# A change to a kernel

A Trainium2 kernel in Tile. Each change is traced through the code before it is run; then its result is given, and at the end why.

## The inputs

From the reference program:

~~~python
D_MODEL = 1024
BATCH = 1
SEQ = 2048
DEPTH = 1
CHUNK = 64
EPS = 1e-6
GDN_HEADS = 4
GDN_DK = 128
GDN_DV = 128
GDN_CONV = 4
GDN_QK = GDN_HEADS * GDN_DK
GDN_W = GDN_HEADS * GDN_DV
MLSTM_HEADS = 4
MLSTM_DH = 64
MLSTM_CONV = 4
MLSTM_W = MLSTM_HEADS * MLSTM_DH
S5_GROUPS = 16
S5_GROUP_CH = 16
S5_STATE = 64
S5_W = S5_GROUPS * S5_GROUP_CH
D_MIX = GDN_W + MLSTM_W + S5_W
D_FF = 2816
FFN_CONV = 3
IN_SPLITS = (GDN_QK, GDN_QK, GDN_W, GDN_W, GDN_HEADS, GDN_HEADS,
             MLSTM_W, MLSTM_W, MLSTM_W, MLSTM_W, MLSTM_HEADS, MLSTM_HEADS,
             S5_W)
D_IN = sum(IN_SPLITS)
kernel_name = 'hybrid_gdn_mlstm_s5_parallel_heads'
_first_inputs = setup_inputs
_narrow_inputs = setup_inputs
~~~

The reference program's inputs, by name, type and shape:

~~~text
x: float32 [1, 2048, 1024]
norm1_w: float32 [1, 1024]
w_in: float32 [1, 1024, 3344]
gdn_conv_w: float32 [1, 4, 1536]
gdn_a_log: float32 [1, 4]
gdn_dt_bias: float32 [1, 4]
gdn_norm_w: float32 [1, 128]
mlstm_conv_w: float32 [1, 4, 512]
mlstm_i_bias: float32 [1, 4]
mlstm_f_bias: float32 [1, 4]
mlstm_norm_w: float32 [1, 64]
s5_lam_re: float32 [1, 16, 64]
s5_lam_im: float32 [1, 16, 64]
s5_log_step: float32 [1, 16, 64]
s5_b_re: float32 [1, 16, 64, 16]
s5_b_im: float32 [1, 16, 64, 16]
s5_c_re: float32 [1, 16, 16, 64]
s5_c_im: float32 [1, 16, 16, 64]
s5_d: float32 [1, 256]
s5_w_glu: float32 [1, 256, 256]
w_out: float32 [1, 1024, 1024]
norm2_w: float32 [1, 1024]
w_up: float32 [1, 1024, 5632]
ffn_conv_w: float32 [1, 3, 5632]
ffn_conv_b: float32 [1, 5632]
w_down: float32 [1, 2816, 1024]
final_norm_w: float32 [1024]
~~~

## The kernel

This version passes the check below. Parts that the changes do not touch are left out, as marked.

~~~python
from contextlib import ExitStack
import concourse.bass as bass
import concourse.tile as tile
from concourse import mybir
from concourse._compat import with_exitstack
F32 = mybir.dt.float32
F32R = mybir.dt.float32r
I32 = mybir.dt.int32
AF = mybir.ActivationFunctionType
ALU = mybir.AluOpType
AX = mybir.AxisListType
SB = bass.MemoryType.SB
PSUM = bass.MemoryType.PSUM
DRAM = bass.MemoryType.DRAM
P = 128
L = 2048
DM = 1024
KD = DM // P
BT = 512
NB = L // BT
NCB = BT // P
H = 4
DFF = 2816
MF = DFF // P
HALF = 1024
EPS = 1e-6
CAP = -1000.0
MAGIC = 12582912.0
NM = 6
LEAD = 4.0
ORDER = ("0123abcdm", "01a2bmc3d", "01ab2m3cd", "01am23bcd")
Q_BUFS, Z_BUFS = 4, 4
C_ID, C_TRI, C_CAPT, C_CAPD, C_MASK, C_UP = 0, 1, 2, 3, 4, 5
C_N = C_UP + 3
def f32(ap):
    return ap.bitcast(F32)
class Clock:
    SEM = 0.26
    DRAIN = {"T": 0.0, "V": 0.12, "A": 0.2, "G": 0.1, "S": 0.0}
    TABLES = {AF.Exp: 1, AF.Silu: 2, AF.Sigmoid: 3, AF.Gelu: 4}
    def __init__(self):
        self.free = {e: 0.0 for e in ("T", "V", "A", "G", "S", "dge", "dma")}
        self.wr, self.rd, self.table, self.slots = {}, {}, None, {}
        self.cold = 0.0
    def size(self, ap):
        n = 1
        for d in ap.shape[1:]:
            n *= d
        return n
# ... lines 50 to 66 left out
    ALL = ((0, 1 << 40),)
    def span(self, ap):
        if ap.space != SB:
            return ap.tensor.name, self.ALL
        dims = sorted((s, n) for s, n in ap.ap[1:] if n > 1 and s)
        size = 1
        while dims and (dims[0][0] <= size or len(dims) > 1 or dims[0][1] > 4):
            s, n = dims.pop(0)
            size += (n - 1) * s
        lo = ap.offset % ap.ap[0][0]
        s, n = dims[0] if dims else (0, 1)
        return ap.tensor.name, tuple((lo + i * s, lo + i * s + size) for i in range(n))
    def after(self, log, span, own, other):
        name, rs = span
        t = 0.0
        for k, (end, by) in log.get(name, {}).items():
            if any(a < hi and lo < b for a, b in k for lo, hi in rs):
                t = max(t, end + own.get(by, other))
        return t
    def note(self, e, op, args, kw):
# ... lines 87 to 114 left out
        for name, rs in outs:
# ... lines 116 to 119 left out
            self.wr[name][rs] = (end, e)
    def last(self, name):
        return max([0.0] + [v[0] for log in (self.wr, self.rd) for v in log.get(name, {}).values()])
    def tile(self, key, bufs, t):
        q = self.slots.setdefault(key, [])
        if len(q) >= bufs:
            self.rd[t.tensor.name] = {self.ALL: (self.last(q[-bufs]), None)}
        q.append(t.tensor.name)
    def slot(self, tag, bufs):
        q = self.slots.get(tag, [])
        return self.last(q[-bufs]) + self.SEM if len(q) >= bufs else 0.0
    def written(self, ap):
        return self.after(self.wr, self.span(ap), {"T": 0.0}, self.SEM)
class Engine:
    def __init__(self, clock, key, eng):
        self.clock, self.key, self.eng = clock, key, eng
    def __getattr__(self, op):
        f = getattr(self.eng, op)
        def call(*args, **kw):
            self.clock.note(self.key, op, args, kw)
            return f(*args, **kw)
        return call
class Pool:
    def __init__(self, clock, pool, name):
        self.clock, self.pool, self.name = clock, pool, name
    def tile(self, shape, dtype, **kw):
        t = self.pool.tile(shape, dtype, **kw)
        if "tag" in kw:
            self.clock.tile(kw["tag"], kw.get("bufs", 1), t)
        return t
class Side:
    def __init__(self, gen):
        self.gen, self.needs = gen, ()
class Hybrid:
    def __init__(self, ctx, tc, ins, cst, out, dbg=None):
        self.ctx, self.tc, self.nc = ctx, tc, tc.nc
        self.ins, self.cst_d, self.out = ins, cst, out
        self.dbg = dbg or {}
        self.clock = Clock()
        self.V, self.A, self.G, self.T, self.S = (
            Engine(self.clock, k, e) for k, e in zip("VAGTS", (tc.nc.vector, tc.nc.scalar, tc.nc.gpsimd,
                                                               tc.nc.tensor, tc.nc.sync)))
    def pool(self, name, side=None, space=None, ctx=None):
        kw = {}
        if side is not None:
            kw["side"] = side
        if space is not None:
            kw["space"] = space
        else:
            kw["reuse_waits"] = "tile"
        p = (ctx or self.ctx).enter_context(self.tc.tile_pool(name=name, bufs=1, **kw))
        return Pool(self.clock, p, "ps" if space == PSUM else name)
    def rsqrt(self, y, x, t):
        V = self.V
        V.tensor_scalar(out=y.bitcast(I32), in0=x.bitcast(I32), scalar1=1, scalar2=None,
                        op0=ALU.logical_shift_right)
        V.tensor_scalar(out=y.bitcast(I32), in0=y.bitcast(I32), scalar1=-1, scalar2=0x5F3759DF,
                        op0=ALU.mult, op1=ALU.add)
        for _ in range(3):
            V.tensor_tensor(out=t, in0=y, in1=y, op=ALU.mult)
            V.scalar_tensor_tensor(out=t, in0=t, scalar=-0.5, in1=x, op0=ALU.mult, op1=ALU.mult)
            V.scalar_tensor_tensor(out=y, in0=t, scalar=1.5, in1=y, op0=ALU.add, op1=ALU.mult)
    def exp(self, y, x, n, r, q, i):
        V = self.V
        V.tensor_scalar(out=y, in0=x, scalar1=-88.0, scalar2=88.0, op0=ALU.max, op1=ALU.min)
        V.tensor_scalar(out=n, in0=y, scalar1=1.4426950408889634, scalar2=MAGIC, op0=ALU.mult, op1=ALU.add)
        V.tensor_scalar(out=n, in0=n, scalar1=MAGIC, scalar2=None, op0=ALU.subtract)
        V.scalar_tensor_tensor(out=r, in0=n, scalar=-0.693359375, in1=y, op0=ALU.mult, op1=ALU.add)
        V.scalar_tensor_tensor(out=r, in0=n, scalar=2.12194440e-4, in1=r, op0=ALU.mult, op1=ALU.add)
        V.tensor_scalar(out=q, in0=r, scalar1=1.0 / 5040, scalar2=None, op0=ALU.mult)
        for c in (1.0 / 720, 1.0 / 120, 1.0 / 24, 1.0 / 6, 0.5, 1.0):
            V.scalar_tensor_tensor(out=q, in0=q, scalar=c, in1=r, op0=ALU.add, op1=ALU.mult)
        V.tensor_scalar(out=i, in0=n, scalar1=127.0, scalar2=8388608.0, op0=ALU.add, op1=ALU.mult)
        V.scalar_tensor_tensor(out=y, in0=q, scalar=1.0, in1=i.bitcast(F32), op0=ALU.add, op1=ALU.mult)
    def setup(self):
        nc, ins, V, A, S = self.nc, self.ins, self.V, self.A, self.S
        cp = self.const = self.pool("const")
        self.dram = self.pool("dram", space=DRAM)
        self.pctx = ExitStack()
        self.ps = self.pool("ps", space=PSUM, ctx=self.pctx)
        self.ident = cp.tile([P, P], F32, name="ident")
        S.dma_start(out=self.ident, in_=self.cst_d[C_ID])
    def params(self):
        nc, ins, V, A, S, cp = self.nc, self.ins, self.V, self.A, self.S, self.const
        rows = cp.tile([P, P], F32, name="rows", tag="rows", bufs=1)
# ... lines 205 to 213 left out
        for _ in range(2):
            self.w_load()
        cst = self.tp.tile([P, C_N - 1, P], F32, name="cst")
# ... lines 217 to 220 left out
        par = self.par = cp.tile([P, P], F32, name="par")
        tp = self.ps.tile([P, 512], F32, tag="sd", bufs=3, name="tp")
        self.T.transpose(out=tp[:, 0:P], in_=rows, identity=self.ident)
        A.activation(out=par, in_=tp[:, 0:P], func=AF.Copy)
        self.n1w = [par[:, k:k + 1] for k in range(8)]
        self.n2w = [par[:, 8 + k:9 + k] for k in range(8)]
        self.gcw = [[par[:, 16 + t * 12 + i:17 + t * 12 + i] for t in range(4)] for i in range(12)]
# ... lines 228 to 231 left out
        self.gb = cp.tile([P, 16], F32, name="gb")
        self.sg = cp.tile([P, 16], F32, name="sg")
        self.na = cp.tile([P, 4], F32, name="na")
# ... lines 235 to 240 left out
        self.al = cp.tile([P, 4], F32, name="al")
        S.dma_start(out=self.al, in_=ins["gdn_a_log"].to_broadcast([P, 4]))
        self.y_d = self.dram.tile([DM, L], F32, name="y_d")
        self.u_d = self.dram.tile([256, 8, 256], F32, name="u_d")
        self.ys_d = self.dram.tile([256, 8, 256], F32, name="ys_d")
        self.x2_d = self.dram.tile([L, DM], F32, name="x2_d")
        self.h2_d = self.dram.tile([KD, P, HALF], F32, name="h2_d")
        self.inj_d, self.toep_d, self.ca_d = [self.dram.tile([P, 16, P], F32, name=nm)
                                              for nm in ("inj_d", "toep_d", "ca_d")]
        self.r8, self.c8, self.s8 = [cp.tile([P, 16], F32, name=nm) for nm in ("r8", "c8", "s8")]
        self.rot_d = self.dram.tile([P, 16, 64], F32, name="rot_d")
        self.s5c = cp.tile([P, 16], F32, name="s5c")
        V.memset(self.s5c, 0.0)
        self.ss2 = cp.tile([P, L // P, 2], F32, name="ss2")
        self.fpar = cp.tile([P, 4, 44], F32, name="fpar")
        self.gr_d = [self.dram.tile([16, P], F32, name=f"gr{b}") for b in range(NB)]
        self.cr_d = [self.dram.tile([16, P], F32, name=f"cr{b}") for b in range(NB)]
    def ffn_params(self):
        T, A, S, ins = self.T, self.A, self.S, self.ins
        yield 30.0
        for j in range(4):
            r = self.const.tile([P, P], F32, tag="rows", bufs=1, name="rows")
            src = ins["ffn_conv_w"][0, j] if j < 3 else ins["ffn_conv_b"][0]
            self.V.memset(r, 0.0)
            S.dma_start(out=r[0:44, :], in_=src.rearrange("(i p) -> i p", p=P))
            yield r, "sd"
            ps = self.ps.tile([P, 512], F32, tag="sd", bufs=3, name="psr")
            T.transpose(out=ps[:, 0:P], in_=r, identity=self.ident)
            A.activation(out=self.fpar[:, j, :], in_=ps[:, 0:44], func=AF.Copy)
    def split(self, hi, lo, w):
        self.A.activation(out=hi, in_=w, func=AF.Copy)
        self.G.tensor_tensor(out=lo, in0=w, in1=f32(hi), op=ALU.subtract)
    def mm(self, out, part, start, stop):
        lh, ll, rh, rl = part
        self.T.matmul(out=out, lhsT=lh, rhs=rh, start=start, stop=False)
        self.T.matmul(out=out, lhsT=lh, rhs=rl, start=False, stop=False)
        self.T.matmul(out=out, lhsT=ll, rhs=rh, start=False, stop=stop)
    def mm3(self, out, parts):
        for k, part in enumerate(parts):
            self.mm(out, part, k == 0, k == len(parts) - 1)
            yield ()
    def phase_a_pools(self):
        rt = "right"
        self.rctx, self.lctx = ExitStack(), ExitStack()
        self.hp = self.pool("hp", side=rt, ctx=self.rctx)
        self.wp = self.pool("wp", side=rt, ctx=self.rctx)
        self.cv = self.pool("cv", side=rt, ctx=self.rctx)
# ... lines 288 to 292 left out
        w_in = self.w_in = self.ins["w_in"][0]
        self.w_order = [c for b in range(NB) for _, _, c in self.ops_a(b)]
        self.w_raw, self.w_rdy = [], []
        self.w_next = 0
        self.ones = self.tp.tile([P, P], F32, name="ones")
        self.V.memset(self.ones, 1.0)
        self.halo, self.hcon, self.htmp = [self.cv.tile([P, 16, 3], F32, name=nm) for nm in ("halo", "hcon", "htmp")]
        self.htap = self.cv.tile([P, 3, 16], F32, name="htap")
        self.Sst = [self.gp.tile([P, P], F32, tag=f"S{h}", bufs=2, name="S") for h in range(H)]
        for t in self.Sst:
            self.V.memset(t, 0.0)
    def x_pool(self):
        self.xctx = ExitStack()
        self.xp = self.pool("xp", side="right", ctx=self.xctx)
    def mlstm_pool(self):
        self.mp = self.pool("mp", ctx=self.lctx)
        self.Cst = self.mp.tile([P, 2, 65], F32, name="Cst")
        self.V.memset(self.Cst, 0.0)
        self.mst = self.mp.tile([P, 4], F32, name="mst", tag="mst", bufs=2)
        self.V.memset(self.mst, 0.0)
        self.ve = self.mp.tile([P, H, 65], F32, name="ve")
        self.V.memset(self.ve[:, :, 64:65], 1.0)
        self.qz = self.mp.tile([P, 2, 2, BT], F32, name="qz")
        self.G.memset(self.qz, 0.0)
    def w_load(self):
        if self.w_next >= len(self.w_order):
            return
        c = self.w_order[self.w_next]
        self.w_next += 1
        t = self.wp.tile([P, KD, P], F32, tag="wr", bufs=2, name="wr")
        if c is None:
            self.G.memset(t, 0.0)
            for j, c0 in enumerate((2048, 3080)):
                self.S.dma_start(out=t[:, :, 8 * j:8 * j + 8],
                                 in_=self.w_in[:, c0:c0 + 8].rearrange("(k p) c -> p k c", p=P))
        else:
            self.S.dma_start(out=t, in_=self.w_in[:, c:c + P].rearrange("(k p) c -> p k c", p=P))
        self.w_raw.append(t)
    def w_split(self):
        while self.w_raw:
            yield self.w_raw[0], lambda: len(self.w_rdy) < 2, "wh", "wl"
            w = self.w_raw.pop(0)
            hi = self.wp.tile([P, KD, P], F32R, tag="wh", bufs=3, name="wh")
            lo = self.wp.tile([P, KD, P], F32R, tag="wl", bufs=3, name="wl")
            self.split(hi, lo, w)
            self.w_rdy.append((hi, lo))
            self.w_load()
    def x_load(self, i):
        xt = self.xp.tile([P, DM], F32, tag="x", bufs=4, name="xt")
        self.S.dma_start(out=xt, in_=self.ins["x"][0, i * P:(i + 1) * P, :])
        self.xq.append(xt)
    def square_sums(self, xt, ss, junk):
        for j in range(2):
            self.A.activation(out=junk, in_=xt[:, j * 512:(j + 1) * 512], func=AF.Square, accum_out=ss[:, j:j + 1])
    def inv_rms(self, out, ss, t):
        V = self.V
        V.tensor_tensor(out=t, in0=ss[:, :, 0], in1=ss[:, :, 1], op=ALU.add)
        V.tensor_scalar(out=t, in0=t, scalar1=1.0 / DM, scalar2=EPS, op0=ALU.mult, op1=ALU.add)
        self.rsqrt(out, t, ss[:, :, 0])
    def x_first(self):
        ss = self.xp.tile([P, NCB, 2], F32, tag="ss", bufs=2, name="ss")
        rs = self.xp.tile([P, 2, NCB], F32, tag="rs", bufs=2, name="rs")
        for t in range(NCB):
            junk = self.xp.tile([P, 512], F32, tag="junk", bufs=1, name="junk")
            self.square_sums(self.xq[t], ss[:, t, :], junk)
            if t % 2:
                self.inv_rms(rs[:, 0, t - 1:t + 1], ss[:, t - 1:t + 1, :], rs[:, 1, t - 1:t + 1])
        for t, x in enumerate(self.xq):
            r = rs[:, 0, t:t + 1]
            if t < 2:
                self.A.activation(out=x, in_=x, func=AF.Copy, scale=r)
            else:
                self.V.tensor_scalar(out=x, in0=x, scalar1=r, scalar2=None, op0=ALU.mult)
        self.xdone = 0
    def x_prep(self, b):
        for tt in range(NCB):
            self.x_load(b * NCB + tt)
            yield 5.0 if b > 1 else 0.0
        ss = self.xp.tile([P, NCB, 2], F32, tag="ss", bufs=2, name="ss")
        rs = self.xp.tile([P, 2, NCB], F32, tag="rs", bufs=2, name="rs")
        for tt in range(NCB):
            junk = self.xp.tile([P, 512], F32, tag="junk", bufs=1, name="junk")
            self.square_sums(self.xq[tt], ss[:, tt, :], junk)
            yield self.xq[tt], 1.0
        self.inv_rms(rs[:, 0, :], ss, rs[:, 1, :])
        for tt in range(NCB):
            yield rs, 0.5
            xt = self.xq[tt]
            self.A.activation(out=xt, in_=xt, func=AF.Copy, scale=rs[:, 0, tt:tt + 1])
        self.xdone = b
    def to_channels(self, xs, k, wcol, hi, lo, psum):
        ps = self.ps.tile([P, 4, P], F32, tag=psum[0], bufs=psum[1], name="psx")
        for j, x in enumerate(xs):
            self.T.transpose(out=ps[:, j, :], in_=x[:, k * P:(k + 1) * P], identity=self.ident)
        flat = ps.rearrange("p a b -> p (a b)")
        self.A.activation(out=hi, in_=flat, func=AF.Copy, scale=wcol)
        self.V.scalar_tensor_tensor(out=lo, in0=flat, scalar=wcol, in1=f32(hi), op0=ALU.mult, op1=ALU.subtract)
    def norm1(self, b, n, ps, w):
        hi = [self.hp.tile([P, BT], F32R, tag=f"hh{k}", name="hh") for k in range(KD)]
        lo = [self.hp.tile([P, BT], F32R, tag=f"hl{k}", name="hl") for k in range(KD)]
        self.hT = (hi, lo)
        prod = self.proj(ps, *w)
        for k in range(KD):
            tag = f"b{(n + 1 + k % 2) % 3}" if b else "sd"
            yield tag, lambda: self.drained >= min(n - 1 + k, n)
            self.to_channels(self.xq, k, self.n1w[k], hi[k], lo[k], (tag, self.bufs[tag]))
            if k > 1:
                yield lo[k - 2]
                next(prod)
        self.xq = []
        if 0 < b < NB - 1:
            self.add_side(self.x_prep(b + 1))
        elif b == 0:
            self.add_side(self.s5_first())
            self.add_side(self.ffn_params())
        yield from prod
    def proj(self, ps, wh, wl):
        hi, lo = self.hT
        yield from self.mm3(ps, [(wh[:, k, :], wl[:, k, :], hi[k], lo[k]) for k in range(KD)])
    def post(self, steps):
        i = self.posts
        self.posts += 1
        yield lambda: self.posted >= i - 1
        yield from steps
        self.posted += 1
    def halo_sums(self):
        V = self.V
        if self.hblock == 1:
            for t in range(3):
                V.tensor_copy(out=self.htap[:, t, 0:12], in_=self.par[:, 16 + t * 12:28 + t * 12])
                V.tensor_copy(out=self.htap[:, t, 12:16], in_=self.par[:, 64 + t * 4:68 + t * 4])
        tap = lambda t, n: self.htap[:, t, :].unsqueeze(2).to_broadcast([P, 16, n])
        V.tensor_tensor(out=self.hcon, in0=self.halo, in1=tap(0, 3), op=ALU.mult)
        for t, n in ((1, 2), (2, 1)):
            V.tensor_tensor(out=self.htmp[:, :, 0:n], in0=self.halo[:, :, t:3], in1=tap(t, n), op=ALU.mult)
            V.tensor_tensor(out=self.hcon[:, :, 0:n], in0=self.hcon[:, :, 0:n], in1=self.htmp[:, :, 0:n], op=ALU.add)
    def conv4(self, b, ps, ci, taps, out):
        V, A = self.V, self.A
# ... lines 431 to 434 left out
        acc = self.cv.tile([P, BT], F32, tag="acc", bufs=3, name="acc")
        A.activation(out=acc, in_=ps, func=AF.Copy, scale=taps[3])
        if b + 1 < NB:
            A.activation(out=self.halo[:, ci, :], in_=ps[:, BT - 3:BT], func=AF.Copy)
        yield acc
        for d in (1, 2, 3):
            V.scalar_tensor_tensor(out=acc[:, d:BT], in0=ps[:, 0:BT - d], scalar=taps[3 - d], in1=acc[:, d:BT],
                                   op0=ALU.mult, op1=ALU.add)
        if b:
            V.tensor_tensor(out=acc[:, 0:3], in0=acc[:, 0:3], in1=self.hcon[:, ci, :], op=ALU.add)
        self.drained += 1
        yield acc
        for o, sl in out:
            A.activation(out=o, in_=acc[sl, :], func=AF.Silu)
    def follow(self, b, kind, i, ps, st):
        A = self.A
        yield ps
        if kind in "qkv":
            t = self.tp.tile([P, BT], F32, tag="g" + kind, bufs=Q_BUFS if kind == "q" else 4, name="g" + kind)
            ci = 4 * "qkv".index(kind) + i
            yield from self.conv4(b, ps, ci, self.gcw[ci], [(t, slice(0, P))])
            st["tiles"][i].append(t)
            return
        if kind == "mq":
            yield from self.conv4(b, ps, 12 + i, self.mcw[i], [(self.qz[0:64, i, 0, :], slice(0, 64)),
                                                            (self.qz[64:128, i, 1, :], slice(64, 128))])
            return
        if kind == "mk":
            yield from self.conv4(b, ps, 14 + i, self.mcw[2 + i], [(st["mk"][:, i, :], slice(0, P))])
            return
        if kind in "gu":
            yield "acc"
            t = self.cv.tile([P, BT], F32, tag="acc", bufs=3, name="gu")
        if kind == "g":
            A.activation(out=t, in_=ps, func=AF.Copy)
            self.add_side(self.gates(b, t, st), True)
        elif kind == "u":
            us = t.rearrange("p (t n) -> p t n", t=8)
            A.activation(out=us, in_=ps.rearrange("p (n t) -> p t n", t=8), func=AF.Copy)
        elif kind == "z":
            t = self.tp.tile([P, BT], F32, tag="gz", bufs=Z_BUFS, name="gz")
            A.activation(out=t, in_=ps, func=AF.Silu)
            st["z"][i].append(t)
        elif kind == "mv":
            A.activation(out=st["mv"][:, i, :], in_=ps, func=AF.Copy)
        else:
            A.activation(out=st["mo"][:, i, :], in_=ps, func=AF.Sigmoid)
            if i == 1:
                self.ml_live.append(Side(self.mlstm(b, st["mk"], st["mv"], st["mo"], st)))
        self.drained += 1
        if kind == "g":
            yield lambda: "s" in st
        elif kind == "u":
            yield t
            self.S.dma_start(out=self.u_d[i * P:(i + 1) * P, :, b * 64:(b + 1) * 64], in_=us)
            if b == NB // 2 - 1 and i == 1:
                self.add_side(self.s5_part([(self.s5_run, (0, 128, 1))]))
            if b == NB - 1 and i == 1:
                self.xctx.close()
                self.add_side(self.s5_part([(self.s5_run, (128, 128, 4)), (self.s5_glu, ())]))
    @staticmethod
    def ops_a(b):
        qkv = [[(n, h, 512 * j + h * P) for j, n in enumerate("qkv")] for h in range(H)]
        z = [[("z", h, 1536 + h * P)] for h in range(H)]
        m = [(n, j, 2056 + 256 * i + j * P) for i, n in enumerate(("mq", "mk", "mv", "mo")) for j in range(2)]
        ops = [("g", 0, None), ("u", 0, 3088), ("u", 1, 3216)]
        unit = {"m": m}
        for h in range(H):
            unit.update({"0123"[h]: qkv[h], "abcd"[h]: z[h]})
        return sum((unit[c] for c in ORDER[b]), ops)
    def main_a(self):
        self.posts = self.posted = self.drained = self.hblock = n = 0
        for b in range(NB):
            st = {"tiles": [[] for _ in range(H)], "z": [[] for _ in range(H)]}
            for kind, i, _ in self.ops_a(b):
                if kind == "q":
                    yield lambda: len(self.gdn_live) < 4
                if kind in "qz":
                    yield lambda: self.y_done > b * H + i - (Q_BUFS if kind == "q" else Z_BUFS)
                if kind == "mq" and i == 0:
                    yield lambda: not self.ml_busy
                    self.ml_busy = True
                    for nm in ("mk", "mv", "mo"):
                        st[nm] = self.mp.tile([P, 2, BT], F32, tag=nm, name=nm)
                yield lambda: self.w_rdy
                w = self.w_rdy.pop(0)
                if kind == "g":
                    yield lambda: self.xdone >= b
                    yield tuple(self.xq)
                tag = f"b{n % 3}"
                yield w[1], tag, lambda: self.drained >= n - 2
                ps = self.ps.tile([P, BT], F32, tag=tag, bufs=1, name="ps" + kind)
                yield from self.norm1(b, n, ps, w) if kind == "g" else self.proj(ps, *w)
                n += 1
                self.add_side(self.post(self.follow(b, kind, i, ps, st)))
                if kind == "v":
                    self.gdn_live.append(Side(self.gdn(b, i, st["tiles"][i], st["z"][i], st)))
    def decay(self):
        w = [self.const.tile([P, 4], F32, name=f"sw{i}") for i in range(3)]
        wi = self.const.tile([P, 4], I32, name="swi")
        self.exp(self.na, self.al, w[0], w[1], w[2], wi)
        self.V.tensor_scalar(out=self.na, in0=self.na, scalar1=-1.0, scalar2=None, op0=ALU.mult)
    def gates(self, b, gs, gt):
        V, A, S, T = self.V, self.A, self.S, self.T
        gp = self.tp
        yield gs, "sd"
        pt = self.ps.tile([P, NCB, P], F32, tag="sd", bufs=3, name="pt")
# ... lines 542 to 545 left out
        tl = lambda nm, dt=F32, bufs=1, s=shp: gp.tile(s, dt, tag="G" + nm, bufs=bufs, name="G" + nm)
# ... lines 547 to 549 left out
        V.tensor_tensor(out=y, in0=y, in1=bc(self.sg), op=ALU.mult)
        V.scalar_tensor_tensor(out=ay, in0=y, scalar=-1.0, in1=y, op0=ALU.mult, op1=ALU.min)
        self.exp(e, ay, n, r, q, ii)
        if b == 0:
# ... lines 554 to 581 left out
        pc = self.ps.tile([P, 512], F32, tag="sd", bufs=3, name="pc")
# ... lines 583 to 588 left out
        R = tl("R", s=[P, 64])
# ... lines 590 to 598 left out
        pr = self.ps.tile([P, 512], F32, tag="sd", bufs=3, name="pr")
        T.transpose(out=pr[0:64, 0:P], in_=R, identity=self.ident)
        rows = tl("rows", s=[P, P])
        V.memset(rows, 0.0)
        V.tensor_copy(out=rows[0:16, :], in_=pr[0:16, 0:P])
        arow = tl("arow", s=[P, P])
        V.tensor_copy(out=arow[32:48, :], in_=pr[32:48, 0:P])
        V.tensor_tensor_scan(out=rows[32:48, :], data0=arow[32:48, :], data1=arow[32:48, :], initial=-3.0e38,
                             op0=ALU.max, op1=ALU.max)
# ... lines 608 to 610 left out
        pq = self.ps.tile([P, 512], F32, tag="sd", bufs=3, name="pq")
# ... lines 612 to 615 left out
    def gdn(self, b, h, tiles, gz, gt):
        V, A, G, T, S = self.V, self.A, self.G, self.T, self.S
        n = b * H + h
        yield lambda: "cmc" in gt and self.e_done >= n - 1 and len(tiles) == 3
        qT, kT, vT = tiles
        gp = self.gp
# ... lines 622 to 624 left out
        big = lambda nm, bufs=2: gp.tile(sh, F32, tag="g_" + nm, bufs=bufs, name="g_" + nm)
        sm = lambda nm, n=NCB: gp.tile([P, n], F32, tag="s_" + nm, bufs=3, name="s_" + nm)
        side = lambda nm: self.ps.tile(sh, F32, tag="sd", bufs=3, name="sd_" + nm)
# ... lines 628 to 631 left out
        E = big("E")
# ... lines 633 to 639 left out
        D, DT = big("D"), big("DT", 3)
        for c in range(NCB):
            V.scalar_tensor_tensor(out=D[:, c, :], in0=E[:, c, :], scalar=gc[:, c:c + 1],
                                   in1=self.cst[C_CAPD], op0=ALU.subtract, op1=ALU.min, reverse0=True)
        e3 = sm("e3")
        V.tensor_tensor(out=e3, in0=E[:, :, P - 1], in1=gc, op=ALU.subtract)
        egc = sm("egc")
        ssq = sm("ssq", 2 * NCB)
        mkj = lambda: gp.tile([P, P], F32, tag="junk", bufs=1, name="junk")
# ... lines 649 to 679 left out
        M = D
# ... lines 681 to 693 left out
        AT = DT
# ... lines 695 to 712 left out
        for lev in range(1, NM):
# ... lines 714 to 722 left out
            W = gp.tile([P, NCB, 64], F32, tag="g_W", bufs=2, name="g_W")
# ... lines 724 to 741 left out
        W = gp.tile([P, NCB, 64], F32, tag="g_W", bufs=2, name="g_W")
# ... lines 743 to 754 left out
        p = self.ps.tile(sh, F32, tag=tag, bufs=1, name=tag)
        for c in range(NCB):
# ... lines 757 to 764 left out
            S1 = kdec[:, c, :] if c + 1 < NCB else gp.tile([P, P], F32, tag=f"S{h}", bufs=2, name="S")
# ... lines 766 to 799 left out
    def mlstm(self, b, kT, vT, og, gt):
        V, A, G, T, S = self.V, self.A, self.G, self.T, self.S
        mp = self.mp
        tl = lambda nm, s, bufs=1: mp.tile(s, F32, tag="m_" + nm, bufs=bufs, name="m_" + nm)
        sh = [P, H, P]
        s1 = tl("s1", [P, 16])
        def rows(c):
            t = tl("Mr", sh, 2)
            S.dma_start(out=t, in_=self.cr_d[b][c * H:(c + 1) * H, :].unsqueeze(0).to_broadcast(sh))
            return t
        Mn = rows(0)
        yield Mn, kT, vT, "sd"
        for c in range(NCB):
# ... lines 813 to 817 left out
            pk = self.ps.tile([P, 512], F32, tag="sd", bufs=3, name="pk")
# ... lines 819 to 836 left out
            mn = mp.tile([P, 4], F32, tag="mst", bufs=2, name="mst")
# ... lines 838 to 849 left out
            pg = self.ps.tile(sh, F32, tag="sd", bufs=3, name="pg")
# ... lines 851 to 855 left out
            pi = self.ps.tile([P, 512], F32, tag="sd", bufs=3, name="pi")
# ... lines 857 to 864 left out
            pn = self.ps.tile([P, 512], F32, tag="sd", bufs=3, name="pn")
# ... lines 866 to 869 left out
            pu = self.ps.tile([P, 512], F32, tag="sd", bufs=3, name="pu")
# ... lines 871 to 900 left out
        for j in range(2):
            yield "sd"
            pt = self.ps.tile([P, NCB, P], F32, tag="sd", bufs=3, name="pty")
# ... lines 904 to 912 left out
    def s5_setup(self, pool):
        V, A, G, T, S, ins = self.V, self.A, self.G, self.T, self.S, self.ins
        NG = 16
        tl = lambda nm, s, dt=F32: pool.tile(s, dt, tag="t_" + nm, name="t_" + nm)
# ... lines 917 to 921 left out
        M, AD, SB = ALU.mult, ALU.add, ALU.subtract
# ... lines 923 to 927 left out
        ctk = lambda nm: pool.tile([P, 4, P], F32, tag="t_ctk", bufs=2, name=nm)
# ... lines 929 to 942 left out
        pp = self.ps.tile([P, 512], F32, tag="sd", bufs=3, name="pp")
        T.transpose(out=pp[:, 0:P], in_=rows, identity=self.ident)
        pc = self.ps.tile([P, 4, P], F32, tag="sd", bufs=3, name="pc")
# ... lines 946 to 1042 left out
        NQ = 4
        for q0 in range(0, NG, NQ):
            sl = slice(q0, q0 + NQ)
            bq = lambda x: x[:, sl].unsqueeze(2).to_broadcast([P, NQ, 16])
            qt = lambda nm, n: pool.tile([P, NQ, n, 16], F32, tag="t_" + nm, bufs=2, name="t_" + nm)
            CA, IT = qt("CA", 9), qt("IT", 8)
# ... lines 1049 to 1059 left out
            for g0 in range(0, NQ, 4):
                yield IT, CA, "sd"
                pi = self.ps.tile([P, 4, P], F32, tag="sd", bufs=3, name="pi")
                pk = self.ps.tile([P, 4, P], F32, tag="sd", bufs=3, name="pk")
# ... lines 1064 to 1069 left out
                KT = ctk("t_KT")
# ... lines 1071 to 1115 left out
        S.dma_start(out=self.rot_d, in_=rot.rearrange("p g i e n -> p g (i e n)"))
    def s5_first(self):
        self.xctx.close()
        c = ExitStack()
        yield from self.s5_setup(self.pool("s5s", side="right", ctx=c))
        c.close()
        self.x_pool()
        yield from self.x_prep(1)
    def s5_run(self, ep, n0, N, QG):
        V, A, G, T, S = self.V, self.A, self.G, self.T, self.S
        M, AD, SB = ALU.mult, ALU.add, ALU.subtract
        more = n0 + N < L // 8
        W = N + 1 if more else N
        NI = -(-W // 16)
        tl = lambda nm, b=1, w=N: ep.tile([P, QG, w], F32, tag="e_" + nm, bufs=b, name="e_" + nm)
        chunks = lambda d, g: d[16 * g:16 * g + 16, :, n0:n0 + N].rearrange("h t n -> t h n")
        def table(nm, b, w, d, g0):
            t = tl(nm, b, w)
            S.dma_start(out=t, in_=d[:, g0:g0 + QG, :])
            return t
        def load(g0):
            U = tl("U", 2)
            for g in range(QG):
                S.dma_start(out=U[:, g, :], in_=chunks(self.u_d, g0 + g))
            return U, table("inj", 2, P, self.inj_d, g0), table("rot", 1, 64, self.rot_d, g0)
        yield 1.0
        nxt = load(0)
        for g0 in range(0, 16, QG):
# ... lines 1144 to 1161 left out
            pi = self.ps.tile([P, QG, N], F32, tag="sd", bufs=3, name="pi")
# ... lines 1163 to 1186 left out
            py = self.ps.tile([P, QG, N], F32, tag="sd", bufs=3, name="py")
# ... lines 1188 to 1194 left out
    def s5_glu(self, ep):
        V, A, T, S = self.V, self.A, self.T, self.S
        NH = 128
        wg = ep.tile([P, 2, 256], F32, name="wg")
        S.dma_start(out=wg, in_=self.ins["s5_w_glu"][0].rearrange("(k p) c -> p k c", p=P))
        yield wg
        for nh in range(2):
            ns = slice(nh * NH, (nh + 1) * NH)
            us, gs = [], []
            for hf in range(2):
                u = ep.tile([P, 8, NH], F32, tag="e_u", bufs=2, name="e_u")
                y = ep.tile([P, 8, NH], F32, tag="e_y", bufs=2, name="e_y")
# ... lines 1207 to 1216 left out
            for mo in range(2):
                yo = ep.tile([P, NH, 8], F32, tag="e_u", bufs=2, name="e_yo")
                for t0 in range(0, 8, 4):
                    pz = self.ps.tile([P, 4, NH], F32, tag="sd", bufs=3, name="pz")
# ... lines 1221 to 1223 left out
                    sg = ep.tile([P, 4, NH], F32, tag="e_sg", bufs=1, name="e_sg")
# ... lines 1225 to 1231 left out
    def s5_part(self, parts):
        yield lambda: not self.s5_busy
        self.s5_busy = True
        for part, args in parts:
            c = ExitStack()
            yield from part(self.pool("s5e", ctx=c), *args)
            c.close()
        self.s5_busy = False
    def w_out_load(self, wo, st):
        raw = []
        def load(k):
            w = st.tile([P, DM], F32, tag="o_w", bufs=2, name="o_w")
            self.S.dma_start(out=w, in_=self.ins["w_out"][0, k * P:(k + 1) * P, :])
            raw.append(w)
        for k in range(2):
            load(k)
        for k in range(KD):
            yield raw[0]
            w = raw.pop(0)
            wh = wo.tile([P, DM], F32R, name=f"woh{k}")
            wl = wo.tile([P, DM], F32R, name=f"wol{k}")
# ... lines 1253 to 1257 left out
    def out_prod(self, xs, y):
        yh, yl = y
        for c in range(2):
# ... lines 1261 to 1265 left out
            ps = self.ps.tile([P, 512], F32, tag=tag, bufs=self.bufs[tag], name="pso")
# ... lines 1267 to 1276 left out
    def part(self, kind):
        return self.fw.tile([P, KD, P], F32R, tag=kind, bufs=4, name=kind)
    def raw(self):
        return self.fw.tile([P, KD, P], F32, tag="f_wr", bufs=2, name="f_wr")
    def mixed(self):
        return self.y_done == NB * H and self.ml_done == NB and len(self.wout) == KD
    def ffn_pools(self):
        self.wctx.close()
        self.lctx.close()
        self.pctx.close()
        self.ps = self.pool("ps2", space=PSUM)
        self.bufs = {"big": 5, "sd": 3, "y": 1, "yh": 2, "yl": 2}
        kp = self.pool("kp", ctx=self.rctx)
        self.h2t = [kp.tile([P, KD, HALF], F32R, name=f"h2{e}") for e in "hl"]
        self.h2 = [[t[:, k, :] for k in range(KD)] for t in self.h2t]
        self.fw = self.pool("fw", ctx=self.rctx)
        self.op = self.pool("op", ctx=self.octx)
        self.ffn_plan()
    def out_proj(self):
# ... lines 1296 to 1299 left out
        def y_ahead():
            for i in range(n):
                yield lambda: i < 2 or i - 2 in read
                yield (lambda: self.y_done >= (i // NCB + 1) * H and self.ml_done > i // NCB), "y"
                y = oe.tile([P, KD, P], F32, tag="y", bufs=1, name="y")
                S.dma_start(out=y, in_=self.y_d[:, i * P:(i + 1) * P].rearrange("(k p) t -> p k t", p=P))
                yield y, "yh", "yl"
                yh, yl = [oe.tile([P, KD, P], F32R, tag=nm, bufs=2, name=nm) for nm in ("yh", "yl")]
                self.split(yh, yl, y)
                ys.append((yh, yl))
        def x_ahead():
            for i in range(n):
                yield lambda: i == 0 or i - 1 in free or self.early is not None
                if self.early is None:
                    x = oe.tile([P, DM], F32, tag="xe", bufs=1, name="xe")
                else:
# ... lines 1316 to 1319 left out
                    x = self.op.tile([P, DM], F32, tag="o_x", bufs=2, name="o_x")
                S.dma_start(out=x, in_=self.ins["x"][0, i * P:(i + 1) * P, :])
                xs.append((x, self.early is not None))
        def after(i, x, late, junk):
# ... lines 1324 to 1328 left out
            if late:
                yield ss, 0.3
                rs = self.op.tile([P, 2], F32, tag="n_rs", bufs=4, name="n_rs")
# ... lines 1332 to 1335 left out
        def again(e):
            yield lambda: e == 0 or e - 1 in free
            if e:
                rs = self.op.tile([P, 2, e], F32, name="rs2")
                self.inv_rms(rs[:, 0, :], self.ss2[:, 0:e, :], rs[:, 1, :])
            for i in range(e):
                x = oe.tile([P, DM], F32, tag="xe", bufs=1, name="xe")
                S.dma_start(out=x, in_=self.x2_d[i * P:(i + 1) * P, :])
                yield x
                yield from self.norm2(i, x, rs[:, 0, i:i + 1])
# ... lines 1346 to 1363 left out
    def norm2(self, i, x, r):
        self.A.activation(out=x, in_=x, func=AF.Copy, scale=r)
        t0 = i * P % HALF
        for j in range(0, KD, 4):
            yield x, "sd"
            ps = self.ps.tile([P, 4, P], F32, tag="sd", bufs=3, name="psx")
            for k in range(4):
                self.T.transpose(out=ps[:, k, :], in_=x[:, (j + k) * P:(j + k + 1) * P], identity=self.ident)
            h = self.op.tile([P, 4, P], F32, tag="n_h", bufs=2, name="n_h")
# ... lines 1373 to 1380 left out
    class Weights:
        def __init__(self, k, order):
            self.k, self.order, self.n = k, order, 0
            self.rawq, self.rdy = [], []
        def load(self):
            if self.n >= len(self.order) or len(self.rawq) >= 2:
                return
            kind, m = self.order[self.n]
            self.n += 1
            t, k = self.k.raw(), self.k
            if kind == "u":
                k.S.dma_start(out=t, in_=k.ins["w_up"][0][:, m * P:(m + 1) * P].rearrange("(k p) c -> p k c", p=P))
            else:
                k.S.dma_start(out=t.rearrange("p k c -> p (k c)"), in_=k.ins["w_down"][0][m * P:(m + 1) * P, :])
            self.rawq.append(t)
        def split(self):
            if not self.rawq:
                return
            w = self.rawq.pop(0)
            hi, lo = self.k.part("f_wh"), self.k.part("f_wl")
            self.k.split(hi, lo, w)
            self.rdy.append((hi, lo))
            self.load()
        def ahead(self, n):
            if len(self.rdy) < n:
                self.split()
        def take(self, n):
            while len(self.rdy) < n:
                self.split()
            r, self.rdy = self.rdy[:n], self.rdy[n:]
            return r
    def ffn_plan(self):
        self.groups = [[m, m + 1] for m in range(0, MF, 2)]
        NH = L // HALF
# ... lines 1415 to 1423 left out
        for kind, hf, i in jobs:
            order += [("u", i), ("u", MF + i)] if kind == "U" else [("d", m) for m in self.groups[i]]
        self.fws = self.Weights(self, order)
    def up_prod(self, wh, wl, q):
        hh, hl = self.h2
        yield wl, "big"
        ps = self.ps.tile([P, BT], F32, tag="big", bufs=5, name="psf")
        qq = slice(q * BT, (q + 1) * BT)
        yield from self.mm3(ps, [(wh[:, k, :], wl[:, k, :], hh[k][:, qq], hl[k][:, qq]) for k in range(KD)])
        return ps
    def up_first(self):
        self.u0 = []
        for side in range(2):
            (wh, wl), = self.fws.take(1)
            for q in range(2):
                self.u0.append((yield from self.up_prod(wh, wl, q)))
                self.fws.ahead(2)
    def ffn(self, fp):
        V, A, G, T, S, ins = self.V, self.A, self.G, self.T, self.S, self.ins
        NT, NH, groups, ws = HALF // P, L // HALF, self.groups, self.fws
        fnw = fp.tile([P, DM], F32, name="fnw")
        S.dma_start(out=fnw, in_=ins["final_norm_w"].unsqueeze(0).to_broadcast([P, DM]))
        halo = fp.tile([P, 44, 2], F32, name="f_halo")
        V.memset(halo, 0.0)
        hh, hl = self.h2
        acc, mids, d_done = {}, {}, [0] * NH
        def acc_load(hf, t):
            a = fp.tile([P, DM], F32, tag="f_acc", bufs=NT, name="f_acc")
            S.dma_start(out=a, in_=self.x2_d[hf * HALF + t * P:hf * HALF + (t + 1) * P, :])
            acc[hf, t] = a
        hq = []
        def h_load(k):
            x = fp.tile([P, HALF], F32, tag="f_hx", bufs=2, name="f_hx")
            S.dma_start(out=x, in_=self.h2_d[k])
            hq.append(x)
        def h_next():
            for k in range(KD):
                x = hq.pop(0)
                A.activation(out=hh[k], in_=x, func=AF.Copy)
                (G if k % 3 == 2 else V).tensor_tensor(out=hl[k], in0=x, in1=f32(hh[k]), op=ALU.subtract)
                if k + 2 < KD:
                    h_load(k + 2)
                yield 3.0
            self.h2_done = True
        def final_sums(hf, todo):
            for ts in ((0, 1, 2, 3), (4, 5), (6, 7)):
                n = len(ts)
                ss = fp.tile([P, 4, 2], F32, tag="f_ss", bufs=4, name="f_ss")
                rs = fp.tile([P, 2, 4], F32, tag="f_rs", bufs=4, name="f_rs")
                for j, t in enumerate(ts):
                    a = acc[hf, t]
                    for c in range(2):
                        yield lambda: d_done[hf] > 2 * t + c
                        yield a
                        junk = fp.tile([P, 512], F32, tag="f_junk", bufs=1, name="f_junk")
# ... lines 1479 to 1484 left out
        def finals(hf, todo):
            out = self.out[0, hf * HALF:(hf + 1) * HALF, :]
            for i in range(NT):
# ... lines 1488 to 1491 left out
                if hf + 1 < NH:
                    ot = fp.tile([P, DM], F32, tag="f_ot", bufs=2, name="f_ot")
# ... lines 1494 to 1508 left out
        for kind, hf, i in self.jobs:
            if kind == "U":
# ... lines 1511 to 1516 left out
                for side in range(2):
# ... lines 1518 to 1520 left out
                    for q in range(2):
# ... lines 1522 to 1526 left out
                        rw = fp.tile([P, BT + 2], F32, tag="f_raw", bufs=2, name="f_raw")
                        cv = fp.tile([P, BT], F32, tag="f_cv", bufs=4, name="f_cv")
# ... lines 1529 to 1538 left out
                mh = fp.tile([P, HALF], F32R, tag="f_mh", bufs=4, name="f_mh")
                ml = fp.tile([P, HALF], F32R, tag="f_ml", bufs=4, name="f_ml")
# ... lines 1541 to 1550 left out
            else:
# ... lines 1552 to 1558 left out
                for t in range(NT):
                    tt = slice(t * P, (t + 1) * P)
                    yield lambda: (hf, t) in acc
                    for c in range(2):
# ... lines 1563 to 1565 left out
                        ps = self.ps.tile([P, 512], F32, tag=tag, bufs=self.bufs[tag], name="psd")
# ... lines 1567 to 1572 left out
                    if t in (1, 3):
                        ws.ahead(2)
    def add_side(self, gen, first=False):
        self.misc.insert(0 if first else len(self.misc), Side(gen))
    def active(self):
        return self.misc + self.gdn_live[:3] + self.ml_live
# ... lines 1579 to 1593 left out
    def step(self, sd):
        self.cur = sd
        try:
            y = next(sd.gen)
        except StopIteration:
            for q in (self.gdn_live, self.ml_live, self.misc):
                if sd in q:
                    q.remove(sd)
            return False
        sd.needs = y if isinstance(y, tuple) else (y,)
        sd.at = max(self.now, self.clock.free["T"])
        return True
# ... lines 1606 to 1620 left out
    def finish_sides(self, cond=lambda: True):
        self.drive(None, cond)
    def run(self):
        self.now = 0.0
        self.bufs = {"b0": 1, "b1": 1, "b2": 1, "sd": 3, "sq0": 1, "sq1": 1, "e_X": 1, "acc": 3, "wh": 3, "wl": 3,
                     "y": 1, "yh": 2, "yl": 2}
# ... lines 1627 to 1632 left out
        self.xq, self.xdone = [], -1
# ... lines 1634 to 1650 left out
        self.bufs = {"big": 5, "sd": 3}
# ... lines 1652 to 1655 left out
def kernel_body(ctx: ExitStack, tc: tile.TileContext, *aps, dbg=None):
    names = _INS
    ins = dict(zip(names, aps[:len(names)]))
    cst, out = aps[len(names)], aps[len(names) + 1]
    k = Hybrid(ctx, tc, ins, cst, out, dbg)
    with tc.manual_schedule():
        k.run()
        if dbg:
            dbg(k)
        k.rctx.close()
_INS = ['x', 'norm1_w', 'w_in', 'gdn_conv_w', 'gdn_a_log', 'gdn_dt_bias', 'gdn_norm_w',
# ... lines 1667 to 1670 left out
_OUTS = [((1, 2048, 1024), 'float32')]
# ... lines 1672 to 1687 left out
def kernel(**inputs):
# ... lines 1689 to 1695 left out
    for name in _INS + ["const"]:
        a = _constants() if name == "const" else _np.ascontiguousarray(inputs[name])
        arrays[f"in_{name}_dram"] = a
        args.append(nc.dram_tensor(f"in_{name}_dram", a.shape, _mybir.dt.from_np(a.dtype), kind="ExternalInput").ap())
    for i, (shape, dtype) in enumerate(_OUTS):
        dt = _mybir.dt.from_np(_np.dtype(dtype))
        args.append(nc.dram_tensor(f"out_{i}_dram", shape, dt, kind="ExternalOutput").ap())
# ... lines 1703 to 1708 left out
~~~

## The check

Each version is built for the chip and then run in the instruction-level simulator with its race detector on. The run must end, and the outputs must be finite and agree with the reference within bounds. A version can fail by a data race, a semaphore race, a deadlock, NaN or inf, wrong values, a read of memory that it has not written, or a refusal by the build. The simulator fills memory that was never written with NaN and refuses most reads of bytes that still belong to an earlier tile. Tile gives a tile its slot at its first write; tiles of one tag take their slots in the order in which the code first writes them, while other ready work may be reordered; a deadlock over slots is found when the kernel is built.

## Change 1, to the kernel above

~~~diff
--- before.py
+++ after.py
@@ -387,25 +387,60 @@
         flat = ps.rearrange("p a b -> p (a b)")
         self.A.activation(out=hi, in_=flat, func=AF.Copy, scale=wcol)
         self.V.scalar_tensor_tensor(out=lo, in0=flat, scalar=wcol, in1=f32(hi), op0=ALU.mult, op1=ALU.subtract)
-    def norm1(self, b, n, ps, w):
-        hi = [self.hp.tile([P, BT], F32R, tag=f"hh{k}", name="hh") for k in range(KD)]
-        lo = [self.hp.tile([P, BT], F32R, tag=f"hl{k}", name="hl") for k in range(KD)]
+    def norm1(self, n, ps, w):
+        hi, lo = self.h_tiles()
         self.hT = (hi, lo)
         prod = self.proj(ps, *w)
         for k in range(KD):
-            tag = f"b{(n + 1 + k % 2) % 3}" if b else "sd"
-            yield tag, lambda: self.drained >= min(n - 1 + k, n)
-            self.to_channels(self.xq, k, self.n1w[k], hi[k], lo[k], (tag, self.bufs[tag]))
+            yield "sd", lambda: self.drained >= min(n - 1 + k, n)
+            self.to_channels(self.xq, k, self.n1w[k], hi[k], lo[k], ("sd", self.bufs["sd"]))
             if k > 1:
                 yield lo[k - 2]
                 next(prod)
         self.xq = []
-        if 0 < b < NB - 1:
+        self.add_side(self.s5_first())
+        self.add_side(self.ffn_params())
+        yield from prod
+    def h_tiles(self):
+        return ([self.hp.tile([P, BT], F32R, tag=f"hh{k}", name="hh") for k in range(KD)],
+                [self.hp.tile([P, BT], F32R, tag=f"hl{k}", name="hl") for k in range(KD)])
+    def norm_next(self, b, n):
+        hi, lo = [], []
+        self.hN = (hi, lo)
+        tags = [f"b{n % 3}" if k in (0, 2, 4) else "sd" for k in range(KD)]
+        yield lambda: self.xdone >= b and self.drained >= n - 2
+        yield tuple(self.xq)
+        for k in range(KD):
+            yield tags[k], lambda: self.kdone > k
+            hi.append(self.hp.tile([P, BT], F32R, tag=f"hh{k}", name="hh"))
+            lo.append(self.hp.tile([P, BT], F32R, tag=f"hl{k}", name="hl"))
+            self.to_channels(self.xq, k, self.n1w[k], hi[k], lo[k], (tags[k], self.bufs[tags[k]]))
+        self.xq = []
+        if b < NB - 1:
             self.add_side(self.x_prep(b + 1))
-        elif b == 0:
-            self.add_side(self.s5_first())
-            self.add_side(self.ffn_params())
-        yield from prod
+    def proj_next(self, ps, wh, wl):
+        hi, lo = self.hT = self.hN
+        yield lambda: len(lo) > 4
+        for k in range(KD):
+            yield lambda: len(lo) > k
+            yield lo[k]
+            self.mm(ps, (wh[:, k, :], wl[:, k, :], hi[k], lo[k]), k == 0, k == KD - 1)
+    def last_two(self, b, n, ops, take, follow):
+        pr = []
+        self.kdone = 0
+        for j, (kind, i) in enumerate(ops):
+            w, ps = yield from take(kind, i, n + j)
+            pr.append((kind, i, ps, self.proj(ps, *w)))
+            if j == 0:
+                self.add_side(self.norm_next(b + 1, n + 2), True)
+        for k in range(KD):
+            for p in pr:
+                yield next(p[3])
+            self.kdone = k + 1
+        for kind, i, ps, g in pr:
+            for _ in g:
+                pass
+            follow(kind, i, ps)
     def proj(self, ps, wh, wl):
         hi, lo = self.hT
         yield from self.mm3(ps, [(wh[:, k, :], wl[:, k, :], hi[k], lo[k]) for k in range(KD)])
@@ -506,7 +541,7 @@
         self.posts = self.posted = self.drained = self.hblock = n = 0
         for b in range(NB):
             st = {"tiles": [[] for _ in range(H)], "z": [[] for _ in range(H)]}
-            for kind, i, _ in self.ops_a(b):
+            def take(kind, i, n):
                 if kind == "q":
                     yield lambda: len(self.gdn_live) < 4
                 if kind in "qz":
@@ -518,17 +553,31 @@
                         st[nm] = self.mp.tile([P, 2, BT], F32, tag=nm, name=nm)
                 yield lambda: self.w_rdy
                 w = self.w_rdy.pop(0)
-                if kind == "g":
+                if n == 0:
                     yield lambda: self.xdone >= b
                     yield tuple(self.xq)
+                if b and kind == "g":
+                    yield lambda: len(self.hN[1]) > 4
                 tag = f"b{n % 3}"
                 yield w[1], tag, lambda: self.drained >= n - 2
-                ps = self.ps.tile([P, BT], F32, tag=tag, bufs=1, name="ps" + kind)
-                yield from self.norm1(b, n, ps, w) if kind == "g" else self.proj(ps, *w)
-                n += 1
+                return w, self.ps.tile([P, BT], F32, tag=tag, bufs=1, name="ps" + kind)
+            def follow(kind, i, ps):
                 self.add_side(self.post(self.follow(b, kind, i, ps, st)))
                 if kind == "v":
                     self.gdn_live.append(Side(self.gdn(b, i, st["tiles"][i], st["z"][i], st)))
+            ops = [op[:2] for op in self.ops_a(b)]
+            last = ops[-2:] if b < NB - 1 else []
+            for kind, i in ops[:len(ops) - len(last)]:
+                w, ps = yield from take(kind, i, n)
+                if kind == "g":
+                    yield from self.norm1(n, ps, w) if b == 0 else self.proj_next(ps, *w)
+                else:
+                    yield from self.proj(ps, *w)
+                n += 1
+                follow(kind, i, ps)
+            if last:
+                yield from self.last_two(b, n, last, take, follow)
+                n += 2
     def decay(self):
         w = [self.const.tile([P, 4], F32, name=f"sw{i}") for i in range(3)]
         wi = self.const.tile([P, 4], I32, name="swi")
~~~

### Trace

1. The diff, hunk by hunk.
- `norm1(n, ps, w)` serves block 0 only; its psx tiles use `sd`, and its hi/lo tiles come from `h_tiles`.
- `norm_next` is a new side. It writes the next block's `hh{k}`/`hl{k}` (one slot each) through psx tiles in `b{n % 3}` for k = 0, 2, 4 and in `sd` otherwise.
- `proj_next` runs the gate projection as these tiles appear.
- `last_two` takes two weight pairs and two PSUM banks, interleaves the two products by k, and publishes `kdone`.
- `main_a` is split into `take`, `follow` and a loop. It still pops `w_rdy` (tags `wh`, `wl`, bufs 3).

2. Which ops are the last two? Each block has 3 + 12 + 4 + 8 = 27 ops. `ORDER[0]` ends in `m`, so block 0 ends with mo0, mo1. `ORDER[1]` ends in `3d`, giving v3, z3. `ORDER[2]` ends in `cd`, giving z2, z3. Block 3 has `last = []`. For block 0, n is 25, 26, and the next g has n = 27.

3. Banks: can a psx tile meet a live product? mo0 sits in b1 (25 % 3) and mo1 in b2. `norm_next` gets 27, hence b0, whose last product was op 24. Its wait `self.drained >= n - 2` is drained >= 25, so op 24's drain has been emitted. The g of block 1 also wants b0. It waits for `len(self.hN[1]) > 4`, reached once k = 4, the last b0 psx, has been emitted. Tag order in b0 is op 24, k = 0, k = 2, k = 4, g. No bank is shared.

4. Does the new `hh0` overwrite the old one too early? `self.kdone = k + 1` follows `yield next(p[3])` for both products, and `mm3` yields after emitting its three matmuls. `norm_next` waits for `kdone > k`. So at k = 0 both last products have emitted their k = 0 reads, and at k = 7 both have emitted all eight. Earlier ops of the block are complete. Every reader of a slot precedes its new writer in the code, so Tile's release wait points backwards.

5. Does a last product pick up the new tiles through `self.hT`? `proj` reads `self.hT` at its first `next`, inside `last_two`. `proj_next` sets `self.hT = self.hN` only afterwards. Eight `next` calls emit eight k steps, and `for _ in g: pass` only finishes the generators. `start` and `stop` fall at k = 0 and k = 7 in both paths.

6. Could `self.hN` be missing or old at g? `norm_next` sets it in its first step. The side is inserted at position 0 with empty needs, and main yields at least sixteen times before g. The selection in `drive` is left out. An eligible side with no needs has ample chances, so this remains a small doubt.

7. Waits in `take`: z3 of block 1 needs y_done > 1*4 + 3 - 4 = 3, meaning block 0's heads are done. z3 of block 2 needs y_done > 7, block 1's heads. Neither waits on the op held back with it. For j = 1 the bank wait is drained >= n - 1, also met by earlier ops. There is no generator-level cycle here.

8. Weight slots before the change. `w_split` continues when `len(self.w_rdy) < 2` and `wh`, `wl` report free. Main popped one pair and emitted its whole product before the next pop. The maximum was one pair in use plus two ready, three in all, equal to bufs 3. A fourth tile was created only after the oldest pair's readers had been emitted.

9. Weight slots now. Name the last two pairs A, B and the next block's first two C, D. Before `last_two`, the previous op's pair P is in use and `w_rdy` = [A, B]. `take` j = 0 pops A, so C may be split; it takes P's slot, whose reads are all emitted. `w_rdy` = [B, C]. `take` j = 1 pops B, so `w_rdy` = [C] and its length is 1 < 2. `w_split` may now create D. Live pairs are A, B and C, which fill all three slots; D's slot is A's. A has up to 24 matmuls still to be emitted.

10. Does the `"wh"` need stop it? `slot` returns `self.last(q[-bufs]) + self.SEM`, with q[-3] = A. `last` takes the latest access already noted. At the pop of B, A's `wh` and `wl` have only their split and no matmul, so the time lies in the past and the slot is called free. The later reads are unknown to it. During the interleave it reports A's newest emitted read plus 0.26, and B's three matmuls and side work fall between reads of A. The use of `slot` inside `ready` is left out; the printed function contains no test that A is still to be read.

11. Is D's raw weight there? `wr` has two slots, and each `w_split` ends in `self.w_load()`. The split of B loads D, so D's data was requested one full split earlier. Sixteen product steps (48 matmuls) pass before g pops C, so the D split has a long window. A late C only shifts D further into that window.

12. Effect of D's split on the queues. `self.A.activation(out=hi, ...)` writes the slot of A's `wh`; Tile makes it wait for A's release, which follows A's k = 7 matmuls, emitted later. `manual_schedule` keeps the written order here. ScalarE's queue is strict FIFO per the Trainium skill's PSUM page, so every later activation stands behind it. GpSimd's write into A's `wl` slot likewise waits.

13. Does TensorE need a later activation before A's k = 7? `norm_next` emits the k = 0 transposes into b0, then `self.A.activation(out=hi, in_=flat, ...)`. The k = 2 transposes use b0 again with bufs 1 and need that activation to finish reading. They can be emitted once `kdone > 2`, before A's k = 7 matmuls. The TensorE page says matmuls start and complete in program order, a transpose being one of them. So A's k = 7 stands behind the k = 2 transposes, these behind the k = 0 activation, this behind D's split, and that behind A's k = 7. The cycle closes. The gdn, mlstm and S5 sides share TensorE and ScalarE in the same window and add further chances for it.

14. Could the cycle be avoided? Only if D's split is emitted after A's last matmul, or no TensorE work dependent on a later activation comes before it. Nothing in `last_two` or `w_split` enforces either; it rests on timings in the left-out `drive` and `ready`.

15. x tiles: `norm_next` waits for `xdone >= b` and clears `xq` after k = 7, then adds `x_prep(b + 1)` if b < 3. The xp pool closes at u1 of block 3, after g of block 3 consumed all eight lo tiles, so the readers were emitted.

16. Weighing: h tiles, banks and x tiles hold. The weight ring is the fault: two pairs are held unread while `len(self.w_rdy) < 2` still allows two ready, which asks four pairs of three slots. The write to the fourth waits for readers placed later in TensorE's queue, and these wait on ScalarE. The forecast is a deadlock over slots found at build, probably already at the end of block 0. The residual chance of passing lies in the unseen driver's timing.

Verdict before the run: it deadlocks (chance of passing: 27 in 100).

### Result

The version deadlocked.

~~~text
DeadlockException: Deadlock detected!
Tile wr_8781 (needed by I-8782, InstDMACopy from kernel.py::140) is waiting for a slot of tag 'wr' (without tag= or offset=, a tile's tag is its name) of pool 'wp' (bufs=2); all of that tag's slots are held by wr_8648, wr_8683.
Tile wh_8777 (needed by I-8779, InstActivation from kernel.py::140) is waiting for a slot of tag 'wh' (without tag= or offset=, a tile's tag is its name) of pool 'wp' (bufs=3); all of that tag's slots are held by wh_8538, wh_8644, wh_8679.
Tile pu_8867 (needed by I-8868, InstMatmult from kernel.py::140) is waiting for a slot of tag 'sd' of pool 'ps' (bufs=3); all of that tag's slots are held by pn_8861, psx_8848, sd_o_8804.
If the tiles on a line above must be live at the same time, raise bufs= for their tag or give some of them another tag.
  line 1752, in kernel: with _tile.TileContext(nc) as tc:
~~~

## Trying a fix

Steps 9 to 13 found this fault: wh_8777 is D's first split tile, and wh_8538, wh_8644, wh_8679 are A, B, C. wr_8781 and pu_8867 likely wait behind it. A repair can keep D unsplit until A's reads are emitted; a limit on w_rdy needs no SBUF.

~~~diff
--- before.py
+++ after.py
@@ -294,4 +294,5 @@
         self.w_order = [c for b in range(NB) for _, _, c in self.ops_a(b)]
         self.w_raw, self.w_rdy = [], []
+        self.w_room = 2
         self.w_next = 0
         self.ones = self.tp.tile([P, P], F32, name="ones")
@@ -331,5 +332,5 @@
     def w_split(self):
         while self.w_raw:
-            yield self.w_raw[0], lambda: len(self.w_rdy) < 2, "wh", "wl"
+            yield self.w_raw[0], lambda: len(self.w_rdy) < self.w_room, "wh", "wl"
             w = self.w_raw.pop(0)
             hi = self.wp.tile([P, KD, P], F32R, tag="wh", bufs=3, name="wh")
@@ -433,4 +434,5 @@
             pr.append((kind, i, ps, self.proj(ps, *w)))
             if j == 0:
+                self.w_room = 1
                 self.add_side(self.norm_next(b + 1, n + 2), True)
         for k in range(KD):
@@ -438,4 +440,5 @@
                 yield next(p[3])
             self.kdone = k + 1
+        self.w_room = 2
         for kind, i, ps, g in pr:
             for _ in g:
~~~

After the first take, at most one ready pair may stand beside the two held ones, so three slots suffice. The limit returns to two only when all reads of A and B are emitted. The second take can still get its pair, because an empty w_rdy permits a split. No memory is added. What remains is a hidden fault in the new ordering of psx tiles, banks or sides, which the first deadlock may have masked. Chance of passing: 80 in 100.

The patched version passed the check.

The run confirms that the build completes and the outputs pass; the patched version was not run on a chip. The patch cures the fault. It gives up splitting D during the interleave, and between the two pops it can also hold back C, which would still have had a slot. `bufs=4` for `wh` and `wl` would take 8 KiB more per partition, which the pools open beside `s5s` do not leave, so it is no mend by itself; untried. That `wr_8781` and `pu_8867` wait behind D was called only likely.

## Why change 1 failed

When all slots of its tag are held, a tile's first write waits until an earlier tile of its tag is released, so in the written order that `manual_schedule` keeps, the last reads of that earlier tile must not depend on work queued behind the write. This comes from the language description and the message. Before the change, `main_a` emitted a pair's whole product before the next pop, so one pair in use and two ready filled the three slots.

On a chip. The build stops while the instructions are being ordered, so no program exists and nothing reaches a chip.

The trace in hindsight. Steps 9 and 10 decided it: four pairs over three slots, with no printed test that the oldest is still to be read. Step 13 closed the cycle through the single slot of b0; the message instead shows TensorE stuck on tag `sd`, with psx_8848 among its holders, so the `sd` route, only touched on there through the side work, is likely the one met.

Step 2's count holds: 3 + 12 + 4 + 8 is 27. Step 16 is wrong in "probably already at the end of block 0": pn_8861 and pu_8867 are `mlstm` tiles, and the first `mlstm` side is added by the `follow` of mo1, after block 0's `last_two` has emitted its products, so the stop comes at the end of a later block. Step 10 rested on the left-out `ready` and step 13 on the left-out `drive`; the result settles that the split was admitted before the held pair's last matmuls. Step 6's doubt about `hN` is not what the message reports; the patched version leaves those lines alone and passes.

To carry over. When a change holds two weight pairs before finishing either product, recount held plus ready plus newly split pairs against `bufs`, and check whether the split-ahead condition counts pairs already popped but not yet read.
